# A change to a kernel

A Trainium2 kernel in Tile. Each change is traced through the code before it is run; then its result is given, and at the end why.

## The inputs

From the reference program:

~~~python
D_MODEL = 1024
BATCH = 1
SEQ = 4096
DEPTH = 1
DEC_BATCH = 8
DEC_SEQ = 1
PAST_LEN = 4096
PAGE_SIZE = 128
A_HEADS = 4
A_DK = 128
A_DV = 128
A_WIDTH = A_HEADS * A_DV
A_QKV = 3 * A_WIDTH
CONV_W = 4
CHUNK = 64
B_HEADS = 8
B_KV_HEADS = 2
B_HD = 64
B_GROUP = B_HEADS // B_KV_HEADS
B_WIDTH = B_HEADS * B_HD
B_KV_WIDTH = B_KV_HEADS * B_HD
WINDOW = 128
BLOCK = 128
ROPE_THETA = 10000.0
MIX_WIDTH = A_WIDTH + B_WIDTH
DEEPNORM_ALPHA = (2 * DEPTH) ** 0.25
DEEPNORM_BETA = (8 * DEPTH) ** -0.25
LN_EPS = 1e-5
RMS_EPS = 1e-6
L2_EPS = 1e-6
OFF_A_QKV = 0
OFF_A_Z = OFF_A_QKV + A_QKV
OFF_A_BETA = OFF_A_Z + A_WIDTH
OFF_A_DECAY = OFF_A_BETA + A_HEADS
OFF_B_Q = OFF_A_DECAY + A_HEADS
OFF_B_K = OFF_B_Q + B_WIDTH
OFF_B_V = OFF_B_K + B_KV_WIDTH
OFF_B_Z = OFF_B_V + B_KV_WIDTH
PROJ_COLS = OFF_B_Z + B_WIDTH
kernel_name = "hymba_gdn_swa_sink_decode_step"
~~~

The reference program's inputs, by name, type and shape:

~~~text
x_prompt: float32 [1, 4096, 1024]
x_sample: float32 [8, 1, 1024]
state_conv: float32 [1, 8, 3, 1536]
state_delta: float32 [1, 8, 4, 128, 128]
cache_swa_k: float32 [1, 8, 128, 2, 64]
cache_swa_v: float32 [1, 8, 128, 2, 64]
c_prompt: float32 [1, 1024]
c_sample: float32 [8, 1024]
w_ada: float32 [1, 1024, 3072]
b_ada: float32 [1, 3072]
w_in: float32 [1, 1024, 3336]
conv_w: float32 [1, 4, 1536]
a_log: float32 [1, 4]
dt_bias: float32 [1, 4]
norm_a: float32 [1, 128]
sinks: float32 [1, 8]
w_out: float32 [1, 1024, 1024]
ln_g: float32 [1, 1024]
ln_b: float32 [1, 1024]
~~~

## The kernel

This version passes the check below. Parts that the changes do not touch are left out, as marked.

~~~python
import numpy as np
import concourse.bass as bass
import concourse.tile as tile
import concourse.bacc as bacc
from concourse import mybir
from concourse.bass_utils import run_bass_kernel_spmd
from contextlib import ExitStack
F32 = mybir.dt.float32
F16 = mybir.dt.float16
BF16 = mybir.dt.bfloat16
AF = mybir.ActivationFunctionType
ALU = mybir.AluOpType
PSUM = bass.MemoryType.PSUM
DRAM = bass.MemoryType.DRAM
D = 1024
NB = 8
OFF_AZ = 1536
OFF_BD = 2048
OFF_BQ = 2056
OFF_BK = 2568
OFF_BZ = 2824
WS = 64.0
IWS = 1.0 / WS
ALPHA = 2.0 ** 0.25
# ... lines 25 to 27 left out
OUTS = ["y_prompt", "y_sample", "conv_p", "delta_p", "swa_k_p", "swa_v_p",
        "conv_s", "delta_s", "swa_k_s", "swa_v_s"]
def body(ctx, tc, I, O, seq):
    nc = tc.nc
    NS = seq // 256
    NT = seq // 128
    pe, act, dve, pool, sp = nc.tensor, nc.scalar, nc.vector, nc.gpsimd, nc.sync
    def mm(out, l, r, st=True, sp_=True):
        pe.matmul(out, l, r, start=st, stop=sp_)
    cst = ctx.enter_context(tc.tile_pool(name="cst", bufs=1))
    dr = ctx.enter_context(tc.tile_pool(name="dr", bufs=1, space=DRAM))
    cf = cst.tile([128, 704], F32, name="cf")
    sp.dma_start(cf, I["cf"])
    ident = cf[:, 0:128]
    ones = cf[:, 256:384]
    lv0 = cf[:, 384:640]
    c16 = cst.tile([128, 256], F16, name="c16")
# ... lines 45 to 47 left out
    cb = cst.tile([128, 256], BF16, name="cb")
# ... lines 49 to 54 left out
    smc = cst.tile([128, 20], F32, name="smc")
# ... lines 56 to 58 left out
    nega = cst.tile([128, 4], F32, name="nega")
# ... lines 60 to 63 left out
    shiftT = cst.tile([128, 8, 9], F32, name="shiftT")
    scaleT = cst.tile([128, 8, 9], F32, name="scaleT")
    gateT = cst.tile([128, 8, 9], F32, name="gateT")
    cols = cst.tile([128, 128], F32, name="cols")
    cw64 = cst.tile([128, 12], F32, name="cw64")
    hsT = cst.tile([128, 8, 16], F16, name="hsT")
    fS = cst.tile([128, NT, 4], F32, name="fS")
    msT = cst.tile([128, 8, 8], F32, name="msT")
    def cwj(j, blk):
        return cols[:, 24 + 12 * j + blk:25 + 12 * j + blk]
    normc = cols[:, 72:73]
    hD = dr.tile([NS, 128, 4096], F16, name="hD")
    oD = dr.tile([NT, 128, 512], F32, name="oD")
    wD = dr.tile([6, 2, 128, 1024], F16, name="wD")
    wS = dr.tile([2, 8, 128, 3584], F16, name="wS")
    bD = dr.tile([NT, 128, 512], F32, name="bD")
    D1 = [dr.tile([32, 1024], F32, name=f"D1_{i}") for i in range(2)]
    D2 = [dr.tile([32, 1024], F32, name=f"D2_{i}") for i in range(2)]
    wv = I["w_in"][0].rearrange("(k p) c -> p k c", p=128)
    av = I["w_ada"][0].rearrange("(k p) c -> p k c", p=128)
    def softplus_ops(t, x, out, shape, nm):
        ab = t.tile(shape, F32, name=nm + "ab", bufs=2)
        dve.scalar_tensor_tensor(ab, x, -1.0, x, op0=ALU.mult, op1=ALU.max)
        u = t.tile(shape, F32, name=nm + "u", bufs=2)
        act.activation(u, ab, AF.Exp, scale=-1.0)
        p = t.tile(shape, F32, name=nm + "p", bufs=2)
        dve.tensor_scalar(p, u, LOG1P[-1], None, op0=ALU.mult)
        for c in LOG1P[-2::-1]:
            dve.scalar_tensor_tensor(p, p, c, u, op0=ALU.add, op1=ALU.mult)
        dve.scalar_tensor_tensor(out, x, 0.0, p, op0=ALU.max, op1=ALU.add)
    hpx = ctx.enter_context(ExitStack())
    hp = hpx.enter_context(tc.tile_pool(name="hp", bufs=2))
    with ExitStack() as p1:
        w1a = p1.enter_context(tc.tile_pool(name="w1a", bufs=1))
        w1b = p1.enter_context(tc.tile_pool(name="w1b", bufs=1))
        wf = p1.enter_context(tc.tile_pool(name="wf", bufs=2))
        w1p = p1.enter_context(tc.tile_pool(name="w1p", bufs=1))
        stg = p1.enter_context(tc.tile_pool(name="stg", bufs=2))
        wk = p1.enter_context(tc.tile_pool(name="wk", bufs=2))
        sml = p1.enter_context(tc.tile_pool(name="sml", bufs=2))
        pga = p1.enter_context(tc.tile_pool(name="pga", bufs=1, space=PSUM))
        pxt = p1.enter_context(tc.tile_pool(name="pxt", bufs=1, space=PSUM))
        pst = p1.enter_context(tc.tile_pool(name="pst", bufs=1, space=PSUM))
        pj = p1.enter_context(tc.tile_pool(name="pj", bufs=2, space=PSUM))
        pgi = p1.enter_context(tc.tile_pool(name="pgi", bufs=3, space=PSUM))
        def tr_ps(shape, dt=F32):
            return pst.tile(shape, dt, name="tr")
        def xt_ps(shape, dt=F32):
            return pxt.tile(shape, dt, name="xt")
        def load_x(s):
            xs = []
            for a in range(2):
                x = wf.tile([128, D], F32, name="x", bufs=2)
                sp.dma_start(x, I["x_prompt"][0, s * 256 + a * 128:s * 256 + (a + 1) * 128, :])
                xs.append(x)
            return xs
        def xt_tr(xs, pools, kps=range(4)):
            out = []
            for kp, p in zip(kps, pools):
                ps = p.tile([128, 2, 256], F32, name={id(pxt): "xt", id(pj): "pj"}.get(id(p), "tr"))
                for kk in range(2):
                    k = 2 * kp + kk
                    for a in range(2):
                        pe.transpose(ps[:, kk, a * 128:(a + 1) * 128], xs[a][:, k * 128:(k + 1) * 128], ident)
                out.append(ps)
            return out
        rows = wf.tile([128, 128], F32, name="dec", bufs=2)
# ... lines 131 to 134 left out
        crow = wf.tile([9, D], F32, name="th", bufs=1)
        sp.dma_start(crow[0:1, :], I["c_prompt"])
        sp.dma_start(crow[1:9, :], I["c_sample"])
        xs_rows = wk.tile([8, D], F32, name="U", bufs=1)
# ... lines 139 to 143 left out
        cT = w1p.tile([128, 8, 9], F32, name="cT")
        dve.tensor_copy(cT, ps)
        cT16 = w1p.tile([128, 2, 8, 9], F16, name="cT16")
# ... lines 147 to 152 left out
        def gate_cols():
            part, dst, one = 2, gateT, 1.0
            for blk in range(8):
                cc = part * 8 + blk
                ps = xt_ps([128, 9])
                for hf in range(2):
                    st = stg.tile([128, 4, 256], F32, name="stg")[:, 0:2].rearrange("p a (b c) -> p (a b) c", c=128)
                    sp.dma_start(st, av[:, 4 * hf:4 * hf + 4, cc * 128:(cc + 1) * 128])
                    for k in range(4):
                        mm(ps, st[:, k, :], cT[:, 4 * hf + k, :], hf + k == 0, hf + k == 4)
                dve.tensor_scalar(dst[:, blk, :], ps, cols[:, cc:cc + 1], one, op0=ALU.add, op1=ALU.add)
                yield
        def split(dst_h, dst_l, src):
            act.activation(dst_h, src, AF.Copy, scale=WS)
            dve.scalar_tensor_tensor(dst_l, src, WS, dst_h, op0=ALU.mult, op1=ALU.subtract)
        rps = [pgi.tile([9, 512], F32, name="pgi") for _ in range(3)] + [pga.tile([9, 512], F32, name="pga")]
        nbig = [0]
        def big():
            nbig[0] += 1
            return wk.tile([128, 1024], F32, name=("Aqk", "Kd", "Vn")[nbig[0] % 3], bufs=2)
        xp = xt_tr(xs, (pj, pj, pxt, pst))
        for k in range(8):
            w16 = wk.tile([128, 2, 2, 1024], F16, name="kqv", bufs=2)
# ... lines 176 to 183 left out
        arow = wk.tile([9, 2048], F32, name="kqv", bufs=2)
# ... lines 185 to 189 left out
        ps = pgi.tile([128, 16, 9], F32, name="pgi")
# ... lines 191 to 195 left out
        ps = pgi.tile([128, 8, 8], F32, name="pgi")
        for k in range(8):
            pe.transpose(ps[:, k, :], xs_rows[:, k * 128:(k + 1) * 128], ident[0:8, 0:8])
        hs32 = wk.tile([128, 8, 8], F32, name="ut", bufs=1)
# ... lines 200 to 204 left out
        def load_w1(g):
            t = (w1a if g < 8 else w1b).tile([128, 2, 8, 128], F16, name=f"w1_{g}")
            st = big().rearrange("p (k c) -> p k c", k=8)
            sp.dma_start(st, wv[:, :, g * 128:(g + 1) * 128])
            split(t[:, 0], t[:, 1], st)
            w1[g] = t
        wbd = w1p.tile([128, 8, 16], F16, name="wbd")
        wbd32 = wk.tile([128, 8, 8], F32, name="r", bufs=1)
        def load_bd():
            sp.dma_start(wbd32, wv[:, :, OFF_BD:OFF_BD + 8])
            split(wbd[:, :, 0:8], wbd[:, :, 8:16], wbd32)
        hist = w1p.tile([128, 12, 3], F32, name="hist")
        dve.memset(hist, 0.0)
        S = w1p.tile([128, 4, 128], F32, name="S")
        dve.memset(S, 0.0)
        VTd = [w1p.tile([128, 8, 128], F32, name=f"VTd{i}") for i in range(1)]
        XE = [w1p.tile([128, 2, 4, 128], F16, name=f"XE{i}") for i in range(1)]
        XZ = [w1p.tile([128, 2, 4, 128], F16, name=f"XZ{i}") for i in range(1)]
        V64 = [w1p.tile([128, 2, 4, 64], F16, name=f"V64{i}") for i in range(1)]
        VR = [w1p.tile([128, 2, 4, 64], F16, name=f"VR{i}") for i in range(1)]
        for t in VTd + XE + XZ + V64 + VR:
            pool.memset(t, 0.0)
        def xt(s, xs, pre=()):
            hT = hp.tile([128, 2, 8, 256], F16, name="hT", bufs=2)
            for kp in range(4):
                ps = pre[kp] if kp < len(pre) else xt_tr(xs, (pxt,), (kp,))[0]
                h32 = wf.tile([128, 2, 256], F32, name="h32", bufs=2)
# ... lines 232 to 243 left out
        def front(s, hT, ahead):
# ... lines 245 to 250 left out
            bdS = sml.tile([128, 2, 16], F32, name="bdS")
            act.activation(bdS, bd, AF.Copy, scale=IWS)
            x8 = sml.tile([128, 2, 8], F32, name="x8")
            dve.tensor_add(x8, bdS[:, :, 0:8], bdS[:, :, 8:16])
            be = sml.tile([128, 2, 4], F32, name="be")
            act.activation(be, x8[:, :, 0:4], AF.Tanh, scale=0.5)
            dve.tensor_scalar(be, be, 1.0, 0.5, op0=ALU.add, op1=ALU.mult)
            xd = sml.tile([128, 2, 4], F32, name="xd")
            dve.tensor_add(xd, x8[:, :, 4:8], dtb[:, None, :].to_broadcast([128, 2, 4]))
            g = sml.tile([128, 2, 4], F32, name="g")
            softplus_ops(sml, xd, g, [128, 2, 4], "sp")
            dve.tensor_mul(g, g, nega[:, None, :].to_broadcast([128, 2, 4]))
            dve.tensor_scalar(g, g, -30000.0, None, op0=ALU.max)
            g16 = sml.tile([128, 2, 8], F16, name="g16")
# ... lines 265 to 270 left out
            G = sml.tile([128, 4, 8], F32, name="G")
# ... lines 272 to 274 left out
            eGl = sml.tile([128, 2, 4], F32, name="eGl")
            decs = []
            for c in range(2):
                dec = wf.tile([128, 4, 128], F32, name="dec", bufs=2)
                pg = pga.tile([128, 4, 128], F32, name="pga")
# ... lines 280 to 289 left out
            kqv = wk.tile([128, 8, 256], F32, name="kqv", bufs=2)
            vv = wf.tile([128, 4, 256], F32, name="vv", bufs=1)
            U = wk.tile([128, 8, 128], F32, name="U", bufs=1)
            U16 = wk.tile([128, 2, 8, 128], F16, name="U16", bufs=1)
            Aqk = wk.tile([128, 8, 128], F32, name="Aqk", bufs=2)
            Kd = wk.tile([128, 8, 128], F32, name="Kd", bufs=2)
            Vn = wk.tile([128, 8, 128], F32, name="Vn", bufs=2)
            sse = sml.tile([128, 2, 8], F32, name="sse")
            sc = sml.tile([128, 6, 8], F32, name="sc")
            junk = wf.tile([128, 128], F32, name="junk", bufs=1)
            def group(grp, dst):
                for pr in range(2):
                    b0 = grp * 4 + pr * 2
                    u = wf.tile([128, 2, 259], F32, name="u", bufs=3)
                    pool.tensor_copy(u[:, :, 0:3], hist[:, b0:b0 + 2, :])
                    ps = pj.tile([128, 2, 256], F32, name="pj")
# ... lines 306 to 321 left out
                th = wf.tile([128, 4, 256], F32, name="th", bufs=1)
# ... lines 323 to 341 left out
            for c in range(2):
                cs = slice(c * 128, (c + 1) * 128)
                for hp in range(2):
                    pa = pga.tile([128, 2, 2, 128], F32, name="pga")
# ... lines 346 to 374 left out
        def lanes(s, U):
# ... lines 376 to 380 left out
            LU = w1p.tile([128, 32, 32], F32, name="LU", bufs=1)
            for cg in range(4):
                sp.dma_start(LU[32 * cg:32 * cg + 32].rearrange("p a b -> p (a b)"), d1)
            LV = w1p.tile([128, 8, 32], F32, name="LV", bufs=1)
            dve.tensor_copy(LV.rearrange("p a b -> p (a b)"), lv0)
            lt = w1p.tile([128, 8, 32], F32, name="lt", bufs=1)
# ... lines 387 to 400 left out
            vt16 = w1p.tile([128, 2, 8, 2, 32], F16, name="vt16")
# ... lines 402 to 406 left out
        def gdn_inv(c, U16, vt, vt16):
            V = wk.tile([128, 4, 128], F32, name="V", bufs=2)
            Vo = wk.tile([128, 2, 4, 2, 32], F16, name="Vo", bufs=1)
            xe, xz, v64, vr = XE[0], XZ[0], V64[0], VR[0]
            m0 = 4 * c
            def mm3(out, l, r):
                for n, (a, b) in enumerate(P3):
                    mm(out, l(a), r(b), n == 0, n == 2)
            def sub(dst, src):
                act.activation(dst[0], src, AF.Copy)
                dve.tensor_sub(dst[1], src, dst[0])
            pb = pgi.tile([128, 4, 128], F32, name="pgi")
# ... lines 419 to 423 left out
            px = pgi.tile([128, 4, 2, 32], F32, name="pgi")
# ... lines 425 to 427 left out
            pv = pgi.tile([128, 4, 2, 32], F32, name="pgi")
# ... lines 429 to 433 left out
            pt = pgi.tile([128, 4, 128], F32, name="pgi")
# ... lines 435 to 437 left out
            p2 = pgi.tile([128, 4, 64], F32, name="pgi")
# ... lines 439 to 441 left out
            p3 = pgi.tile([128, 4, 64], F32, name="pgi")
# ... lines 443 to 446 left out
        def gdn_c(s, c, kqv, G, sc, Aqk, Kd, Vn, eGl, V):
            cs = slice(c * 128, (c + 1) * 128)
            m0 = 4 * c
            pk = pgi.tile([128, 4, 128], F32, name="pgi")
            for h in range(4):
                mm(pk[:, h, :], kqv[:, 4 + h, cs], S[:, h, :])
            r = wk.tile([128, 4, 128], F32, name="r", bufs=1)
# ... lines 454 to 456 left out
            pq = pgi.tile([128, 4, 128], F32, name="pgi")
            for h in range(4):
                mm(pq[:, h, :], kqv[:, h, cs], S[:, h, :])
            oq = wk.tile([128, 4, 128], F32, name="oq", bufs=2)
            for h in range(4):
                act.activation(oq[:, h, :], pq[:, h, :], AF.Copy, scale=G[:, 0, m0 + h:m0 + h + 1])
            pw = pgi.tile([128, 4, 128], F32, name="pgi")
            for h in range(4):
                mm(pw[:, h, :], V[:, h, :], r[:, h, :])
            ut = wk.tile([128, 4, 128], F32, name="ut", bufs=1)
            dve.tensor_mul(ut, pw, sc[:, 2, m0:m0 + 4][:, :, None].to_broadcast([128, 4, 128]))
            pS = pgi.tile([128, 4, 128], F32, name="pgi")
# ... lines 469 to 473 left out
            po = pgi.tile([128, 4, 128], F32, name="pgi")
# ... lines 475 to 478 left out
            ss = sml.tile([128, 4], F32, name="ss")
# ... lines 480 to 484 left out
        def prep(i):
            i, hf = divmod(i, 2)
            st = stg.tile([128, 4, 256], F32, name="stg")[:, 0:2].rearrange("p a (b c) -> p (a b) c", c=128)
            sp.dma_start(st, wv[:, 4 * hf:4 * hf + 4, OFF_BQ + 128 * i:OFF_BQ + 128 * i + 128])
            t = stg.tile([128, 4, 2, 256], F16, name="wt", bufs=1)
            t2 = t[:, 0:2].rearrange("p a b (c d) -> p a (b c) d", d=128)
            split(t2[:, 0], t2[:, 1], st)
            sp.dma_start(wD[i, hf], t2.rearrange("p a k c -> p (a k c)"))
        def prep_s(i):
            blk, r = divmod(i, 8)
            u, kp = divmod(r, 2)
            b = stg.tile([128, 4, 256], F32, name="stg")
# ... lines 497 to 515 left out
            t = stg.tile([128, 3, 256], F32, name="stt", bufs=1)
            def split_s(w, src):
                act.activation(w[:, :, 0], src, AF.Copy)
                pool.tensor_tensor(w[:, :, 1], src, w[:, :, 0], op=ALU.subtract)
            def diff(o, x, y):
                pool.tensor_tensor(o, x, y, op=ALU.subtract)
# ... lines 522 to 525 left out
            w = stg.tile([128, 4, 2, 256], F16, name="wt", bufs=1)
            split_s(w, b)
            sp.dma_start(wS[blk, r][:, 0:2048], w.rearrange("p a b c -> p (a b c)"))
            w = stg.tile([128, 4, 2, 256], F16, name="wt", bufs=1)
            split_s(w[:, 0:3], t)
            sp.dma_start(wS[blk, r][:, 2048:3584], w[:, 0:3].rearrange("p a b c -> p (a b c)"))
        def dec_a():
# ... lines 533 to 540 left out
            ul = dt_.tile([128, 12, 8], F32, name="ul", bufs=1)
            us = dt_.tile([128, 12, 8], F32, name="us", bufs=1)
# ... lines 543 to 549 left out
            bds = dt_.tile([8, 16], F32, name="bds", bufs=1)
            act.activation(bds, bd, AF.Copy, scale=IWS)
            bdx = dt_.tile([8, 8, 8], F32, name="bdx", bufs=1)
            b8 = dt_.tile([8, 8], F32, name="b8", bufs=1)
# ... lines 554 to 557 left out
            be = dt_.tile([128, 4, 8], F32, name="dbe", bufs=1)
            act.activation(be, rp[:, 0:4, :], AF.Tanh, scale=0.5)
            dve.tensor_scalar(be, be, 1.0, 0.5, op0=ALU.add, op1=ALU.mult)
            xd = dt_.tile([128, 4, 8], F32, name="dxd", bufs=1)
            dve.tensor_add(xd, rp[:, 4:8, :], dtb[:, :, None].to_broadcast([128, 4, 8]))
            g = dt_.tile([128, 4, 8], F32, name="dg", bufs=1)
            softplus_ops(sml, xd, g, [128, 4, 8], "dsp")
            dve.tensor_mul(g, g, nega[:, :, None].to_broadcast([128, 4, 8]))
            eg = dt_.tile([128, 4, 8], F32, name="deg", bufs=1)
            act.activation(eg, g, AF.Exp)
            yield
            crs = [wf.tile([24, 1024], F32, name="x", bufs=2) for _ in range(2)]
# ... lines 570 to 576 left out
            cbuf = dt_.tile([128, 12, 8, 3], F32, name="cbuf", bufs=1)
            act.activation(cbuf.rearrange("p a b j -> p a (b j)"), cps, AF.Copy)
            y = dt_.tile([128, 12, 8], F32, name="dy", bufs=1)
            y2 = dt_.tile([128, 12, 8], F32, name="dy2", bufs=1)
# ... lines 581 to 588 left out
            cns = [wf.tile([8, 1024], F32, name="x", bufs=2) for _ in range(2)]
# ... lines 590 to 597 left out
            sqp = dt_.tile([128, 12, 8], F32, name="dsq", bufs=1)
# ... lines 599 to 601 left out
            rn = dt_.tile([64, 2], F32, name="drn", bufs=1)
# ... lines 603 to 606 left out
            kq = dt_.tile([128, 4, 8, 2], F32, name="dkq", bufs=1)
# ... lines 608 to 610 left out
            prod = dt_.tile([128, 4, 8], F32, name="dprod", bufs=1)
# ... lines 612 to 614 left out
            qk = dt_.tile([128, 4, 8], F32, name="dqk", bufs=1)
            dve.tensor_copy(qk, qkp)
            oT = dt_.tile([128, 4, 8], F32, name="doT", bufs=1)
            yield
            for b in range(8):
                Sb = wk.tile([128, 4, 128], F32, name="Sb", bufs=1)
# ... lines 621 to 624 left out
                t1 = sml.tile([128, 4], F32, name="dt1")
                dl = sml.tile([128, 4], F32, name="ddl")
# ... lines 627 to 642 left out
            osq = dt_.tile([128, 4, 8], F32, name="dosq", bufs=1)
# ... lines 644 to 646 left out
            of = dt_.tile([32, 2], F32, name="dof", bufs=1)
# ... lines 648 to 660 left out
        def ahead(s):
            if s < NS:
                nxt[0] = xt(s, load_x(s))
# ... lines 664 to 683 left out
        hr = w1p.tile([36, 128], F32, name="hr")
        dve.tensor_copy(hr, hp_)
        sp.dma_start(O["conv_p"][0, 0].rearrange("j (a c) -> a j c", c=128), hr)
    W2 = dict(reuse_waits="tile")
    with ExitStack() as p2:
        wzp = p2.enter_context(tc.tile_pool(name="wzp", bufs=1, side="right", **W2))
        wz = wzp.tile([128, 8, 7, 2, 2, 128], F16, name="wz")
        lnp = p2.enter_context(tc.tile_pool(name="lnp", bufs=1, side="right", **W2))
        gateB = lnp.tile([128, D], F32, name="gateB")
        lng = lnp.tile([128, D], F32, name="lng")
        lnb = lnp.tile([128, D], F32, name="lnb")
        zt = lnp.tile([128, 8, 8], F32, name="ezt")
        p2a = p2.enter_context(ExitStack())
        w2a = p2a.enter_context(tc.tile_pool(name="w2a", bufs=1, **W2))
        wa = p2a.enter_context(tc.tile_pool(name="wa", bufs=2, **W2))
        wk = p2a.enter_context(tc.tile_pool(name="wk2", bufs=2, **W2))
        sml = p2a.enter_context(tc.tile_pool(name="sml2", bufs=2, **W2))
        pss_ = ExitStack()
        p2p = p2a.enter_context(pss_)
        pj = p2p.enter_context(tc.tile_pool(name="pj2", bufs=2, space=PSUM, **W2))
        ptq = p2p.enter_context(tc.tile_pool(name="ptq", bufs=1, space=PSUM, **W2))
        pss = p2p.enter_context(tc.tile_pool(name="pss", bufs=2, space=PSUM, **W2))
        pso = p2p.enter_context(tc.tile_pool(name="pso", bufs=1, space=PSUM, **W2))
        pst = p2p.enter_context(tc.tile_pool(name="pst2", bufs=2, space=PSUM, **W2))
        def tr_ps(shape, dt=F32):
            return pst.tile(shape, dt, name="tr")
        def load2(s):
            hT = hp.tile([128, 2, 8, 256], F16, name="hT", bufs=2)
            sp.dma_start(hT.rearrange("p a k t -> p (a k t)"), hD[s])
            return hT
        hTs = [load2(0)]
        wkv, wq = [w2a.tile([128, n, 2, 2, 4, 128], F16, name=nm) for n, nm in ((2, "wkv"), (4, "wq"))]
        for w, u0, n in ((wkv, 4, 2), (wq, 0, 4)):
            sp.dma_start(w.rearrange("p u f a k c -> p u f (a k c)"), wD[u0:u0 + n].rearrange("u f p x -> p u f x"))
        swam = w2a.tile([128, 256], F32, name="swam")
        sp.dma_start(swam, I["swam"])
        def rope(dst, src, cs, n, nh, t):
            cb_ = cs[0:n, None, None, 0:32].to_broadcast([n, nh, 2, 32])
            sb_ = cs[0:n, None, 32:64].to_broadcast([n, nh, 32])
            dve.tensor_mul(dst, src, cb_)
            dve.tensor_mul(t[:, :, 0, :], src[:, :, 1, :], sb_)
            dve.tensor_mul(t[:, :, 1, :], src[:, :, 0, :], sb_)
            dve.tensor_sub(dst[:, :, 0, :], dst[:, :, 0, :], t[:, :, 0, :])
            dve.tensor_add(dst[:, :, 1, :], dst[:, :, 1, :], t[:, :, 1, :])
        kv16 = {}
        def tile2(i, hT):
            a = i % 2
            ts = slice(a * 128, (a + 1) * 128)
            cs = sml.tile([128, 64], F32, name="cs")
            sp.dma_start(cs, I["rope"][i * 128:(i + 1) * 128, :])
            def prj(dst, w):
                n = 0
                for k in range(8):
                    for hi, wi in ((0, 0), (0, 1), (1, 0)):
                        mm(dst.rearrange("p (u c) -> p u c", c=128), hT[:, hi, k, ts], w[:, :, k // 4, wi, k % 4, :],
                           n == 0, n == 23)
                        n += 1
            pkv = pj.tile([128, 2, 2, 64], F32, name="pj")
            prj(pkv.rearrange("p a b c -> p (a b c)"), wkv)
            pq = pj.tile([128, 8, 2, 32], F32, name="pj")
            prj(pq.rearrange("p a b c -> p (a b c)"), wq)
            kr = wa.tile([128, 2, 2, 32], F32, name="kr", bufs=1)
            kt = wa.tile([128, 2, 2, 32], F32, name="kt", bufs=1)
            rope(kr, pkv[:, 0].rearrange("p a (b c) -> p a b c", b=2), cs, 128, 2, kt)
            v = wa.tile([128, 2, 64], F32, name="v", bufs=1)
            act.activation(v, pkv[:, 1], AF.Copy, scale=IWS)
            v16 = wa.tile([128, 2, 2, 64], F16, name="v16", bufs=4)
# ... lines 751 to 753 left out
            ks = wa.tile([128, 2, 2, 2, 64], F16, name="ks", bufs=1)
# ... lines 755 to 760 left out
            pkt = ptq.tile([128, 4, 128], F16, name="tq")
            for z in range(4):
                pe.transpose(pkt[:, z, :], ks[:, z // 2, z % 2].rearrange("p a b -> p (a b)"), id16)
            kT = wa.tile([128, 2, 2, 128], F16, name="kT", bufs=3)
            act.activation(kT.rearrange("p a b c -> p (a b) c"), pkt, AF.Copy)
            qr = wa.tile([128, 8, 2, 32], F32, name="qr", bufs=1)
            qt = wa.tile([128, 8, 2, 32], F32, name="qt", bufs=1)
            rope(qr, pq, cs, 128, 8, qt)
            qs = wa.tile([128, 8, 2, 64], F16, name="qs", bufs=1)
# ... lines 770 to 772 left out
            pqt = ptq.tile([128, 8, 128], F16, name="tq")
            for h in range(8):
                pe.transpose(pqt[:, h, :], qs[:, h].rearrange("p a b -> p (a b)"), id16)
            qT = wa.tile([128, 8, 128], F16, name="qT", bufs=2)
# ... lines 777 to 781 left out
            Sm = wk.tile([128, 8, 256], F32, name="Sm", bufs=1)
            mx = sml.tile([128, 8], F32, name="mx")
            for hq in range(4):
                pS = pss.tile([128, 2, 256], F32, name="pS")
# ... lines 786 to 798 left out
            nm = sml.tile([128, 8], F32, name="nm")
            dve.tensor_scalar(nm, mx, -1.0, None, op0=ALU.mult)
            sm_ = sml.tile([128, 8], F32, name="sm")
# ... lines 802 to 804 left out
            es = sml.tile([128, 8], F32, name="es")
# ... lines 806 to 808 left out
            ri = sml.tile([128, 8], F32, name="ri")
            dve.reciprocal(ri, sm_)
            yield
            po = pso.tile([128, 8, 64], F32, name="po")
            for h in range(8):
                kv = h // 4
                if h % 2 == 0:
# ... lines 816 to 819 left out
                    PT = wk.tile([128, 2, 2, 2, 128], F16, name="PT", bufs=2)
# ... lines 821 to 830 left out
            ob = wk.tile([128, 4, 2, 64], F32, name="ob", bufs=2)
# ... lines 832 to 834 left out
        def chan(dst, wts):
            n = len(wts)
            for j, (wh, wl, k) in enumerate(wts):
                mm(dst, wh, hsT[:, k, :], j == 0, False)
            for j, (wh, wl, k) in enumerate(wts):
                mm(dst[:, 0:8], wl, hsT[:, k, 0:8], False, j == n - 1)
        def dec_b1(T):
# ... lines 842 to 847 left out
            tl = T.tile([128, 6, 8], F32, name="etl")
            pr = T.tile([128, 6, 8], F32, name="epr")
            act.activation(tl, ps[:, :, 8:16], AF.Copy, scale=IWS)
            dve.scalar_tensor_tensor(pr, ps[:, :, 0:8], IWS, tl, op0=ALU.mult, op1=ALU.add)
            rs_ = T.tile([8, 6, 128], F32, name="ers")
# ... lines 853 to 857 left out
            cs = T.tile([8, 64], F32, name="ecs")
            sp.dma_start(cs, I["rope"][seq:seq + 1, :].to_broadcast([8, 64]))
            qr = wa.tile([8, 8, 2, 32], F32, name="qr", bufs=1)
            kr = T.tile([8, 2, 2, 32], F32, name="ekr")
            t_ = wa.tile([8, 8, 2, 32], F32, name="qt", bufs=1)
            rope(qr, rs_[:, 0:4].rearrange("p a (b c d) -> p (a b) c d", b=2, c=2), cs, 8, 8, t_)
            rope(kr, rs_[:, 4].rearrange("p (b c d) -> p b c d", b=2, c=2), cs, 8, 2, t_[:, 0:2])
            vr = T.tile([8, 128], F32, name="evr")
# ... lines 866 to 868 left out
            qv = T.tile([8, 4, 2, 64], F32, name="eqv")
# ... lines 870 to 873 left out
            Qz = T.tile([128, 576], F32, name="eQz")
# ... lines 875 to 881 left out
            kn = T.tile([128, 8], F32, name="ekn")
            dve.tensor_copy(kn, pk_)
            yield
            ps_s = pso.tile([64, 129], F32, name="po")
            Vc = T.tile([128, 8, 128], F32, name="eVc")
            for b in range(8):
                kc = T.tile([128, 128], F32, name="ekc", bufs=2)
# ... lines 889 to 892 left out
                kT = T.tile([128, 129], F32, name="ekT", bufs=2)
# ... lines 894 to 896 left out
            sk = T.tile([64, 1], F32, name="esk")
            for b in range(8):
                sp.dma_start(sk[8 * b:8 * b + 8, :], I["sinks"].rearrange("o h -> h o"))
            P = T.tile([64, 129], F32, name="eP")
            dve.tensor_scalar(P, ps_s, 0.125, None, op0=ALU.mult)
            mx = T.tile([64, 4], F32, name="emx")
# ... lines 903 to 914 left out
            PT = T.tile([128, 2, 64], F32, name="ePT")
            dve.tensor_copy(PT, ppt)
            pov = pso.tile([128, 64], F32, name="po")
            for b in range(8):
                mm(pov[:, 8 * b:8 * b + 8], Vc[:, b, :], PT[:, 0, 8 * b:8 * b + 8])
            ob = T.tile([128, 8, 8], F32, name="eob")
# ... lines 921 to 926 left out
        tiles = {}
        def start2(i):
            if i < NT:
                if i % 2 == 0 and i > 0:
                    hTs[0] = load2(i // 2)
                tiles[i] = tile2(i, hTs[0])
                next(tiles[i])
        def loadS(w, blk):
            sp.dma_start(w.rearrange("p r q a k c -> p r (q a k c)"), wS[blk].rearrange("r p x -> p r x"))
        with tc.high_priority():
            start2(0)
            start2(1)
        decp = ExitStack()
        dec = dec_b1(decp.enter_context(tc.tile_pool(name="decp", bufs=1, side="right", **W2)))
        for i in range(NT):
            next(tiles[i])
            start2(i + 2)
            next(tiles.pop(i), None)
            if i >= 2 and dec is not None:
                if next(dec, 0) == 0:
                    dec = None
                    decp.close()
            if i == 2:
                loadS(wz, 0)
                sp.dma_start(lng, I["ln_g"][0:1, :].to_broadcast([128, D]))
                sp.dma_start(lnb, I["ln_b"][0:1, :].to_broadcast([128, D]))
                for q in range(2):
                    gp = tr_ps([128, 4, 128])
                    for b in range(4):
                        mm(gp[:, b, :], gateT[:, 4 * q + b, 0:1].to_broadcast([128, 128]), ident)
                    act.activation(gateB[:, q * 512:(q + 1) * 512], gp.rearrange("p a b -> p (a b)"), AF.Copy,
                                   scale=IWS)
        for _ in dec or ():
            pass
        decp.close()
        p2a.close()
        hpx.close()
        wop = p2.enter_context(tc.tile_pool(name="wop", bufs=1, side="right", **W2))
        wo = wop.tile([128, 8, 7, 2, 2, 128], F16, name="wo")
        loadS(wo, 1)
        s2 = p2.enter_context(tc.tile_pool(name="s2", bufs=1, **W2))
        wk = p2.enter_context(tc.tile_pool(name="wk3", bufs=2, **W2))
        sml = p2.enter_context(tc.tile_pool(name="sml3", bufs=2, **W2))
        ppp = p2.enter_context(tc.tile_pool(name="ppp", bufs=6, space=PSUM, **W2))
        pst = p2.enter_context(tc.tile_pool(name="pst3", bufs=2, space=PSUM, **W2))
        B11, T3, B21, B22, T1, T2, T4 = range(7)
        def tmp():
            return s2.tile([128, 4, 128], F32, name="t", bufs=6)
        def quad():
            return s2.tile([128, 2, 4, 128], F16, name="S", bufs=8)
        def split3(src):
            q = quad()
            act.activation(q[:, 0], src, AF.Copy)
            dve.tensor_sub(q[:, 1], src, q[:, 0])
            return q
        def padd(o, x, y, sgn):
            pool.tensor_tensor(o, x, y, op=ALU.add if sgn > 0 else ALU.subtract)
        def block(W, A11, A12, A22, S, done):
            def prod(A, q):
                dst = ppp.tile([128, 512], F32, name="pp")
                n = 0
                for k in range(4):
                    for hi, wi in ((0, 0), (0, 1), (1, 0)):
                        mm(dst.rearrange("p (u c) -> p u c", c=128), A[:, hi, k, :], W[:, k // 2::2, q, wi, k % 2, :],
                           n == 0, n == 11)
                        n += 1
                return dst
            def ut():
                return s2.tile([128, 512], F32, name="u", bufs=4)
            p1 = prod(A11, B11)
            u1 = ut()
            act.activation(u1, p1, AF.Copy)
            p2 = prod(A12, B21)
            p4 = prod(A22, T4)
            p6 = prod(S[1], T2)
            u2 = ut()
            dve.tensor_add(u2, u1, p6)
            dve.tensor_add(u1, u1, p2)
            done(0, 0, u1)
            p5 = prod(S[0], T1)
            u4 = ut()
            dve.tensor_add(u4, u2, p5)
            p7 = prod(S[2], T3)
            dve.tensor_add(u2, u2, p7)
            u3 = ut()
            dve.tensor_add(u3, u2, p5)
            dve.tensor_sub(u2, u2, p4)
            done(1, 0, u2)
            done(1, 1, u3)
            p3 = prod(S[3], B22)
            dve.tensor_add(u4, u4, p3)
            done(0, 1, u4)
        def layer_norm(r, n, eps=1e-5):
            st = sml.tile([128, 2, 6], F32, name="bst")
            mv = sml.tile([128, 2], F32, name="bmv")
            for q in range(2):
                dve.bn_stats(st[0:n, q, :], r[q][0:n])
            dve.bn_aggr(mv[0:n], st[0:n])
            rs = sml.tile([128, 2], F32, name="rs")
            dve.tensor_scalar(rs[0:n, 0:1], mv[0:n, 1:2], eps, None, op0=ALU.add)
            pool.tensor_tensor(rs[0:n, 1:2], rs[0:n, 0:1], half_neg[0:n, 0:1], op=ALU.pow)
            dve.tensor_scalar(rs[0:n, 0:1], mv[0:n, 0:1], -1.0, None, op0=ALU.mult)
            for q in range(2):
                qs_ = slice(512 * q, 512 * q + 512)
                dve.scalar_tensor_tensor(r[q][0:n], r[q][0:n], rs[0:n, 0:1], lng[0:n, qs_], op0=ALU.add, op1=ALU.mult)
                act.activation(r[q][0:n], r[q][0:n], AF.Copy, scale=rs[0:n, 1:2])
                pool.tensor_tensor(r[q][0:n], r[q][0:n], lnb[0:n, qs_], op=ALU.add)
        hq = {}
        def z_sums(s):
            hT = s2.tile([128, 2, 8, 256], F16, name="hT2", bufs=1)
            sp.dma_start(hT.rearrange("p a k t -> p (a k t)"), hD[s])
            def A(t, k, hl):
                return hT[:, hl, 4 * k:4 * k + 4, 128 * t:128 * t + 128]
            t1 = tmp()
            padd(t1, A(1, 0, 0), A(1, 1, 0), 1.0)
            padd(t1, t1, A(1, 0, 1), 1.0)
            padd(t1, t1, A(1, 1, 1), 1.0)
            S1 = split3(t1)
            t2 = tmp()
            padd(t2, t1, A(0, 0, 0), -1.0)
            padd(t2, t2, A(0, 0, 1), -1.0)
            S2 = split3(t2)
            t3 = tmp()
            padd(t3, A(0, 0, 0), A(1, 0, 0), -1.0)
            padd(t3, t3, A(0, 0, 1), 1.0)
            padd(t3, t3, A(1, 0, 1), -1.0)
            S3 = split3(t3)
            padd(t2, A(0, 1, 0), t2, -1.0)
            padd(t2, t2, A(0, 1, 1), 1.0)
            S4 = split3(t2)
            hq[s] = (hT[:, :, 0:4, 0:128], hT[:, :, 4:8, 0:128], hT[:, :, 4:8, 128:256], (S1, S2, S3, S4))
        zq, oq_ = {}, {}
        def z_block(s):
            z = zq[s] = {}
            def done(t, ch, src):
                zs = z[t, ch] = wk.tile([128, 512], F32, name="zs", bufs=4)
                act.activation(zs, src, AF.Silu, scale=IWS)
            block(wz, *hq.pop(s), done)
        def load_o(s):
            o = []
            for t in range(2):
                oa = wk.tile([128, 512], F32, name="oa", bufs=2)
                sp.dma_start(oa, oD[2 * s + t])
                ob = wk.tile([128, 4, 2, 64], F32, name="ob", bufs=2)
                sp.dma_start(ob.rearrange("p j a d -> p (j a d)"), bD[2 * s + t])
                o.append((oa, ob))
            oq_[s] = o
        def mixes(s):
            z = zq.pop(s)
            m = []
            for t, (oa, ob) in enumerate(oq_.pop(s)):
                for h in range(4):
                    hs = slice(h * 128, (h + 1) * 128)
                    dve.scalar_tensor_tensor(oa[:, hs], oa[:, hs], fS[:, 2 * s + t, h:h + 1], z[t, 0][:, hs],
                                             op0=ALU.mult, op1=ALU.mult)
                dve.tensor_mul(ob, ob, z[t, 1].rearrange("p (a j d) -> p j a d", a=2, j=4))
                m.append((oa, ob.rearrange("p j a d -> p (j a d)")))
            return m
        def mix_quads(m):
            f, A = {}, {}
            for t, c in ((1, 0), (1, 1), (0, 0), (0, 1)):
                pm = tr_ps([128, 4, 128])
                for k in range(4):
                    pe.transpose(pm[:, k, :], m[t][c][:, k * 128:(k + 1) * 128], ident)
                f[t, c] = tmp()
                act.activation(f[t, c], pm, AF.Copy)
                if (t, c) != (1, 0):
                    A[t, c] = q = s2.tile([128, 2, 4, 128], F16, name="A", bufs=3)
                    act.activation(q[:, 0], pm, AF.Copy)
                    dve.tensor_sub(q[:, 1], pm, q[:, 0])
            f11, f12, f21, f22 = f[0, 0], f[0, 1], f[1, 0], f[1, 1]
            dve.tensor_add(f22, f21, f22)
            S1 = split3(f22)
            dve.tensor_sub(f21, f11, f21)
            dve.tensor_sub(f11, f22, f11)
            S2 = split3(f11)
            S3 = split3(f21)
            dve.tensor_sub(f12, f12, f11)
            return A[0, 0], A[0, 1], A[1, 1], (S1, S2, S3, split3(f12))
        def out_block(s, Q):
            x = {}
            for t in (0, 1):
                for c in range(2):
                    x[t, c] = wk.tile([128, 512], F32, name="x3", bufs=4)
                    sp.dma_start(x[t, c], I["x_prompt"][0, s * 256 + 128 * t:s * 256 + 128 * t + 128,
                                                        512 * c:512 * c + 512])
            got = []
            def done(t, ch, C):
                pool.tensor_tensor(C, C, gateB[:, 512 * ch:512 * ch + 512], op=ALU.mult)
                dve.scalar_tensor_tensor(x[t, ch], x[t, ch], ALPHA, C, op0=ALU.mult, op1=ALU.add)
                got.append((t, ch))
                if (t, 1 - ch) in got:
                    layer_norm((x[t, 0], x[t, 1]), 128)
                    for c in range(2):
                        sp.dma_start(O["y_prompt"][0, s * 256 + 128 * t:s * 256 + 128 * t + 128,
                                                   512 * c:512 * c + 512], x[t, c])
            block(wo, *Q, done)
        def dec_b2():
            def q4(W, b, qs_, rows, cols):
                return [(W[:, 2 * b + k // 2, q, 0, k % 2, cols], W[:, 2 * b + k // 2, q, 1, k % 2, cols], 4 * r + k)
                        for q, r in zip(qs_, rows) for k in range(4)]
            all_ = slice(0, 128)
            ps = tr_ps([128, 8, 16])
            for b in range(4):
                chan(ps[:, b, :], q4(wz, b, (B11, B21), (0, 1), all_))
            for b in range(4):
                for half in range(2):
                    c0 = (b % 2) * 64
                    chan(ps[64 * half:64 * half + 64, 4 + b, :],
                         q4(wz, 2 * half + b // 2, (B11, T1, B22), (0, 0, 1), slice(c0, c0 + 64)))
            tl = sml.tile([128, 8, 8], F32, name="etl2", bufs=1)
            pr = sml.tile([128, 8, 8], F32, name="epr2", bufs=1)
            act.activation(tl, ps[:, :, 8:16], AF.Copy, scale=IWS)
            dve.scalar_tensor_tensor(pr, ps[:, :, 0:8], IWS, tl, op0=ALU.mult, op1=ALU.add)
            act.activation(zt, pr, AF.Silu)
            dve.tensor_mul(msT, msT, zt)
            m16 = sml.tile([128, 8, 16], F16, name="em16", bufs=1)
            dve.tensor_copy(m16[:, :, 0:8], msT)
            dve.tensor_sub(m16[:, :, 8:16], msT, m16[:, :, 0:8])
            yield
            py = tr_ps([128, 8, 16])
            for blk in range(8):
                w = q4(wo, blk % 4, *(((B11, B21), (0, 1)) if blk < 4 else ((B11, T1, B22), (0, 0, 1))), all_)
                for j, (wh, wl, k) in enumerate(w):
                    mm(py[:, blk, :], wh, m16[:, k, :], j == 0, False)
                for j, (wh, wl, k) in enumerate(w):
                    mm(py[:, blk, 0:8], wl, m16[:, k, 0:8], False, j == len(w) - 1)
            act.activation(tl, py[:, :, 8:16], AF.Copy, scale=IWS)
            dve.scalar_tensor_tensor(tl, py[:, :, 0:8], IWS, tl, op0=ALU.mult, op1=ALU.add)
            dve.tensor_mul(tl, tl, gateT[:, :, 1:9])
            yield
            r = []
            for q in range(2):
                qsl = slice(q * 512, (q + 1) * 512)
                xr = wk.tile([8, 512], F32, name="x3", bufs=4)
                sp.dma_start(xr, I["x_sample"].rearrange("b o d -> (b o) d")[:, qsl])
                p_ = tr_ps([8, 4, 128])
                for b in range(4):
                    pe.transpose(p_[:, b, :], tl[:, 4 * q + b, :], ident)
                dve.scalar_tensor_tensor(xr, xr, ALPHA, p_.rearrange("p a b -> p (a b)"), op0=ALU.mult, op1=ALU.add)
                r.append(xr)
            layer_norm(r, 8)
            for q in range(2):
                sp.dma_start(O["y_sample"].rearrange("b o d -> (b o) d")[:, q * 512:(q + 1) * 512], r[q])
        dec = dec_b2()
        z_sums(0)
        load_o(0)
        z_block(0)
# ... lines 1175 to 1177 left out
        Q = mix_quads(m)
        for s in range(NS):
            if s + 1 < NS:
                load_o(s + 1)
# ... lines 1182 to 1185 left out
            out_block(s, Q)
            if s + 1 < NS:
                Q = mix_quads(m)
            if s >= min(1, NS - 1):
                next(dec, None)
        for _ in dec:
# ... lines 1192 to 1217 left out
def kernel(**inputs):
# ... lines 1219 to 1227 left out
    I, feed = {}, {}
    for k, v in arrays.items():
        feed[f"in_{k}_dram"] = v
        I[k] = nc.dram_tensor(f"in_{k}_dram", v.shape, mybir.dt.from_np(v.dtype), kind="ExternalInput").ap()
    O = {k: nc.dram_tensor(f"out_{k}_dram", shapes[k], F32, kind="ExternalOutput").ap() for k in OUTS}
# ... lines 1233 to 1238 left out
~~~

## The check

Each version is built for the chip and then run in the instruction-level simulator with its race detector on. The run must end, and the outputs must be finite and agree with the reference within bounds. A version can fail by a data race, a semaphore race, a deadlock, NaN or inf, wrong values, a read of memory that it has not written, or a refusal by the build. The simulator fills memory that was never written with NaN and refuses most reads of bytes that still belong to an earlier tile. Tile gives a tile its slot at its first write; tiles of one tag take their slots in the order in which the code first writes them, while other ready work may be reordered; a deadlock over slots is found when the kernel is built.

## Change 1, to the kernel above

~~~diff
--- before.py
+++ after.py
@@ -698,13 +698,12 @@
         wa = p2a.enter_context(tc.tile_pool(name="wa", bufs=2, **W2))
         wk = p2a.enter_context(tc.tile_pool(name="wk2", bufs=2, **W2))
         sml = p2a.enter_context(tc.tile_pool(name="sml2", bufs=2, **W2))
-        pss_ = ExitStack()
-        p2p = p2a.enter_context(pss_)
-        pj = p2p.enter_context(tc.tile_pool(name="pj2", bufs=2, space=PSUM, **W2))
-        ptq = p2p.enter_context(tc.tile_pool(name="ptq", bufs=1, space=PSUM, **W2))
-        pss = p2p.enter_context(tc.tile_pool(name="pss", bufs=2, space=PSUM, **W2))
-        pso = p2p.enter_context(tc.tile_pool(name="pso", bufs=1, space=PSUM, **W2))
-        pst = p2p.enter_context(tc.tile_pool(name="pst2", bufs=2, space=PSUM, **W2))
+        pst = p2.enter_context(tc.tile_pool(name="pst2", bufs=2, space=PSUM, **W2))
+        pso = p2a.enter_context(tc.tile_pool(name="pso", bufs=1, space=PSUM, **W2))
+        pss = p2a.enter_context(tc.tile_pool(name="pss", bufs=2, space=PSUM, **W2))
+        ptq = p2a.enter_context(tc.tile_pool(name="ptq", bufs=1, space=PSUM, **W2))
+        pjx = p2a.enter_context(ExitStack())
+        pj = pjx.enter_context(tc.tile_pool(name="pj2", bufs=2, space=PSUM, **W2))
         def tr_ps(shape, dt=F32):
             return pst.tile(shape, dt, name="tr")
         def load2(s):
@@ -933,49 +932,13 @@
                 next(tiles[i])
         def loadS(w, blk):
             sp.dma_start(w.rearrange("p r q a k c -> p r (q a k c)"), wS[blk].rearrange("r p x -> p r x"))
-        with tc.high_priority():
-            start2(0)
-            start2(1)
-        decp = ExitStack()
-        dec = dec_b1(decp.enter_context(tc.tile_pool(name="decp", bufs=1, side="right", **W2)))
-        for i in range(NT):
-            next(tiles[i])
-            start2(i + 2)
-            next(tiles.pop(i), None)
-            if i >= 2 and dec is not None:
-                if next(dec, 0) == 0:
-                    dec = None
-                    decp.close()
-            if i == 2:
-                loadS(wz, 0)
-                sp.dma_start(lng, I["ln_g"][0:1, :].to_broadcast([128, D]))
-                sp.dma_start(lnb, I["ln_b"][0:1, :].to_broadcast([128, D]))
-                for q in range(2):
-                    gp = tr_ps([128, 4, 128])
-                    for b in range(4):
-                        mm(gp[:, b, :], gateT[:, 4 * q + b, 0:1].to_broadcast([128, 128]), ident)
-                    act.activation(gateB[:, q * 512:(q + 1) * 512], gp.rearrange("p a b -> p (a b)"), AF.Copy,
-                                   scale=IWS)
-        for _ in dec or ():
-            pass
-        decp.close()
-        p2a.close()
-        hpx.close()
-        wop = p2.enter_context(tc.tile_pool(name="wop", bufs=1, side="right", **W2))
-        wo = wop.tile([128, 8, 7, 2, 2, 128], F16, name="wo")
-        loadS(wo, 1)
-        s2 = p2.enter_context(tc.tile_pool(name="s2", bufs=1, **W2))
-        wk = p2.enter_context(tc.tile_pool(name="wk3", bufs=2, **W2))
-        sml = p2.enter_context(tc.tile_pool(name="sml3", bufs=2, **W2))
-        ppp = p2.enter_context(tc.tile_pool(name="ppp", bufs=6, space=PSUM, **W2))
-        pst = p2.enter_context(tc.tile_pool(name="pst3", bufs=2, space=PSUM, **W2))
         B11, T3, B21, B22, T1, T2, T4 = range(7)
         def tmp():
-            return s2.tile([128, 4, 128], F32, name="t", bufs=6)
-        def quad():
-            return s2.tile([128, 2, 4, 128], F16, name="S", bufs=8)
-        def split3(src):
-            q = quad()
+            return s2.tile([128, 4, 128], F32, name="t", bufs=4)
+        def ztmp():
+            return zp.tile([128, 4, 128], F32, name="zt3", bufs=3)
+        def split3(src, pool_):
+            q = pool_.tile([128, 2, 4, 128], F16, name="S", bufs=4)
             act.activation(q[:, 0], src, AF.Copy)
             dve.tensor_sub(q[:, 1], src, q[:, 0])
             return q
@@ -992,7 +955,7 @@
                         n += 1
                 return dst
             def ut():
-                return s2.tile([128, 512], F32, name="u", bufs=4)
+                return zp.tile([128, 512], F32, name="u", bufs=4)
             p1 = prod(A11, B11)
             u1 = ut()
             act.activation(u1, p1, AF.Copy)
@@ -1033,41 +996,41 @@
                 pool.tensor_tensor(r[q][0:n], r[q][0:n], lnb[0:n, qs_], op=ALU.add)
         hq = {}
         def z_sums(s):
-            hT = s2.tile([128, 2, 8, 256], F16, name="hT2", bufs=1)
+            hT = zp.tile([128, 2, 8, 256], F16, name="hT2", bufs=1)
             sp.dma_start(hT.rearrange("p a k t -> p (a k t)"), hD[s])
             def A(t, k, hl):
                 return hT[:, hl, 4 * k:4 * k + 4, 128 * t:128 * t + 128]
-            t1 = tmp()
+            t1 = ztmp()
             padd(t1, A(1, 0, 0), A(1, 1, 0), 1.0)
             padd(t1, t1, A(1, 0, 1), 1.0)
             padd(t1, t1, A(1, 1, 1), 1.0)
-            S1 = split3(t1)
-            t2 = tmp()
+            S1 = split3(t1, zp)
+            t2 = ztmp()
             padd(t2, t1, A(0, 0, 0), -1.0)
             padd(t2, t2, A(0, 0, 1), -1.0)
-            S2 = split3(t2)
-            t3 = tmp()
+            S2 = split3(t2, zp)
+            t3 = ztmp()
             padd(t3, A(0, 0, 0), A(1, 0, 0), -1.0)
             padd(t3, t3, A(0, 0, 1), 1.0)
             padd(t3, t3, A(1, 0, 1), -1.0)
-            S3 = split3(t3)
+            S3 = split3(t3, zp)
             padd(t2, A(0, 1, 0), t2, -1.0)
             padd(t2, t2, A(0, 1, 1), 1.0)
-            S4 = split3(t2)
+            S4 = split3(t2, zp)
             hq[s] = (hT[:, :, 0:4, 0:128], hT[:, :, 4:8, 0:128], hT[:, :, 4:8, 128:256], (S1, S2, S3, S4))
         zq, oq_ = {}, {}
         def z_block(s):
             z = zq[s] = {}
             def done(t, ch, src):
-                zs = z[t, ch] = wk.tile([128, 512], F32, name="zs", bufs=4)
+                zs = z[t, ch] = zp.tile([128, 512], F32, name="zs", bufs=4)
                 act.activation(zs, src, AF.Silu, scale=IWS)
             block(wz, *hq.pop(s), done)
         def load_o(s):
             o = []
             for t in range(2):
-                oa = wk.tile([128, 512], F32, name="oa", bufs=2)
+                oa = zp.tile([128, 512], F32, name="oa", bufs=2)
                 sp.dma_start(oa, oD[2 * s + t])
-                ob = wk.tile([128, 4, 2, 64], F32, name="ob", bufs=2)
+                ob = zp.tile([128, 4, 2, 64], F32, name="ob", bufs=2)
                 sp.dma_start(ob.rearrange("p j a d -> p (j a d)"), bD[2 * s + t])
                 o.append((oa, ob))
             oq_[s] = o
@@ -1096,18 +1059,18 @@
                     dve.tensor_sub(q[:, 1], pm, q[:, 0])
             f11, f12, f21, f22 = f[0, 0], f[0, 1], f[1, 0], f[1, 1]
             dve.tensor_add(f22, f21, f22)
-            S1 = split3(f22)
+            S1 = split3(f22, s2)
             dve.tensor_sub(f21, f11, f21)
             dve.tensor_sub(f11, f22, f11)
-            S2 = split3(f11)
-            S3 = split3(f21)
+            S2 = split3(f11, s2)
+            S3 = split3(f21, s2)
             dve.tensor_sub(f12, f12, f11)
-            return A[0, 0], A[0, 1], A[1, 1], (S1, S2, S3, split3(f12))
+            return A[0, 0], A[0, 1], A[1, 1], (S1, S2, S3, split3(f12, s2))
         def out_block(s, Q):
             x = {}
             for t in (0, 1):
                 for c in range(2):
-                    x[t, c] = wk.tile([128, 512], F32, name="x3", bufs=4)
+                    x[t, c] = s2.tile([128, 512], F32, name="x3", bufs=4)
                     sp.dma_start(x[t, c], I["x_prompt"][0, s * 256 + 128 * t:s * 256 + 128 * t + 128,
                                                         512 * c:512 * c + 512])
             got = []
@@ -1158,7 +1121,7 @@
             r = []
             for q in range(2):
                 qsl = slice(q * 512, (q + 1) * 512)
-                xr = wk.tile([8, 512], F32, name="x3", bufs=4)
+                xr = s2.tile([8, 512], F32, name="x3", bufs=4)
                 sp.dma_start(xr, I["x_sample"].rearrange("b o d -> (b o) d")[:, qsl])
                 p_ = tr_ps([8, 4, 128])
                 for b in range(4):
@@ -1168,21 +1131,63 @@
             layer_norm(r, 8)
             for q in range(2):
                 sp.dma_start(O["y_sample"].rearrange("b o d -> (b o) d")[:, q * 512:(q + 1) * 512], r[q])
+        with tc.high_priority():
+            start2(0)
+            start2(1)
+        zp = None
+        decp = ExitStack()
+        dec = dec_b1(decp.enter_context(tc.tile_pool(name="decp", bufs=1, side="right", **W2)))
+        for i in range(NT):
+            next(tiles[i])
+            start2(i + 2)
+            next(tiles.pop(i), None)
+            if i >= 2 and dec is not None:
+                if next(dec, 0) == 0:
+                    dec = None
+                    decp.close()
+            if i == 2:
+                loadS(wz, 0)
+                sp.dma_start(lng, I["ln_g"][0:1, :].to_broadcast([128, D]))
+                sp.dma_start(lnb, I["ln_b"][0:1, :].to_broadcast([128, D]))
+                for q in range(2):
+                    gp = tr_ps([128, 4, 128])
+                    for b in range(4):
+                        mm(gp[:, b, :], gateT[:, 4 * q + b, 0:1].to_broadcast([128, 128]), ident)
+                    act.activation(gateB[:, q * 512:(q + 1) * 512], gp.rearrange("p a b -> p (a b)"), AF.Copy,
+                                   scale=IWS)
+            if i == max(NT - 4, 2):
+                for _ in dec or ():
+                    pass
+                decp.close()
+                dec = None
+                zp = p2.enter_context(tc.tile_pool(name="zp", bufs=1, side="right", **W2))
+                z_sums(0)
+                load_o(0)
+        pjx.close()
+        with ExitStack() as px:
+            ppp = px.enter_context(tc.tile_pool(name="ppz", bufs=2, space=PSUM, **W2))
+            z_block(0)
+        p2a.close()
+        hpx.close()
+        wop = p2.enter_context(tc.tile_pool(name="wop", bufs=1, **W2))
+        wo = wop.tile([128, 8, 7, 2, 2, 128], F16, name="wo")
+        loadS(wo, 1)
+        s2 = p2.enter_context(tc.tile_pool(name="s2", bufs=1, **W2))
+        sml = p2.enter_context(tc.tile_pool(name="sml3", bufs=2, **W2))
+        ppp = p2.enter_context(tc.tile_pool(name="ppp", bufs=6, space=PSUM, **W2))
         dec = dec_b2()
-        z_sums(0)
-        load_o(0)
-        z_block(0)
         m = mixes(0)
         if NS > 1:
             z_sums(1)
+            load_o(1)
         Q = mix_quads(m)
         for s in range(NS):
             if s + 1 < NS:
-                load_o(s + 1)
                 z_block(s + 1)
                 m = mixes(s + 1)
             if s + 2 < NS:
                 z_sums(s + 2)
+                load_o(s + 2)
             out_block(s, Q)
             if s + 1 < NS:
                 Q = mix_quads(m)
~~~

### Trace

1. The hunks, in order.
- Hunk 1: the phase-two PSUM pools are reopened as `pst` (2, on `p2`), `pso` 1, `pss` 2, `ptq` 1, and `pj` 2 on its own stack `pjx`.
- Hunk 2: the tile loop and the phase-three pools move down. `tmp` goes from 6 to 4 slots, `ztmp` is new (tag `zt3`, 3 slots in `zp`), and `split3` takes a pool, with 4 slots of tag `S` in each.
- Hunk 3: `ut` takes its tiles from `zp`, still 4 slots. The rest of `block` is unchanged.
- Hunk 4: `hT2`, `zs`, `oa` and `ob` move to `zp`.
- Hunk 5: `mix_quads` splits into `s2`, and `x3` moves to `s2`.
- Hunk 6: `xr` moves to `s2`.
- Hunk 7: at `i == max(NT - 4, 2)` the decode generator is drained, `zp` opens on the right, and `z_sums(0)` and `load_o(0)` run. After the loop `pjx` closes, `ppz` opens with `bufs=2`, and `z_block(0)` runs. Then `p2a` and `hpx` close, and `wo`, `s2`, `sml3` and `ppp` (6) open. `load_o` is issued one step earlier.

2. PSUM banks. In the loop there are 2+1+2+1+2 = 8. After `pjx.close()` there are 6, and `ppz` brings that to 8. After `p2a.close()` only `pst` holds 2, and `ppp` adds 6, giving 8 again. A `tr` tile [128,4,128] F32 is 2048 bytes, one bank. `pj` was opened last and closes first. The bank count closes.

3. Names. `block`, `z_sums` and `mixes` are defined before `zp`, `s2` and `ppp` are bound. They are closures over variables of `body`, and the first call of `z_sums` follows `zp = p2.enter_context(...)`. `z_block(0)` follows `ppp = px.enter_context(...)`. `mix_quads` follows the binding of `s2`. `wk` is no longer rebound after `p2a`, but `z_block`, `load_o`, `out_block` and `dec_b2` no longer name it. This closes.

4. The loop with seq = 4096: NT = 32, NS = 16. At i = 2 `loadS(wz, 0)` is issued. At i = 28 `for _ in dec or ()` drains the decode work and `decp.close()` runs, a second close of an empty stack if it had already ended. With `dec = None` the guard `dec is not None` keeps i = 29..31 away from it. `zp` then stands on the right side in the place of closed `decp`, next to `lnp`. `oD` comes from phase one. `load_o(0)` reads `bD[0]` and `bD[1]`, and their `ob` source tiles belong to i = 0 and 1. The store of `bD` is in left-out lines of `tile2`; only the placement before i = 28 is visible.

5. `z_sums(0)` slots. `t1`, `t2` and `t3` fill the three `zt3` slots, and S1..S4 fill the four `S` slots of `zp`. The next call, `z_sums(1)`, comes after `z_block(0)`, which reads them. No fourth `zt3` or fifth `S` is wanted while the readers are still to be written. This closes.

6. `z_block(0)` runs `block` with `ppp` = `ppz`, 2 slots of tag `pp`. How many products are alive at once?
- `p1 = prod(A11, B11)` takes slot 0, and `act.activation(u1, p1, AF.Copy)` is its only reader, so slot 0 is freed.
- `p2 = prod(A12, B21)` takes one slot. Its reader is `dve.tensor_add(u1, u1, p2)`.
- `p4 = prod(A22, T4)` takes the other. Its reader is `dve.tensor_sub(u2, u2, p4)`.
- `p6 = prod(S[1], T2)` is the fourth first write of the tag. It needs the slot of `p2` or of `p4`.

7. Can `p2` be released before `p6` is written? Its reader writes `u1` in place. The line above it is `dve.tensor_add(u2, u1, p6)`, which reads the old `u1`. So the in-place add must follow that read (write after read), and that read must follow `p6`. The release of `p2` therefore waits for `p6`.

8. Can `p4` be released before `p6`? Its reader takes `u2`, and `u2` is first written by `dve.tensor_add(u2, u1, p6)`. It also follows `p5` and `p7`. So `p4` waits for `p6` too.

9. Can reordering help? First writes of one tag keep code order: p1, p2, p4, p6. Moving `p6` ahead of `p4` is not open to the scheduler. Neither reader can go ahead of `p6` without breaking a data dependency. The cycle is p6 → slot of p2 or p4 → its reader → `u2 = u1 + p6` → p6. The old `ppp` had 6 slots, so three or more live products (p2, p4, p6, later p4, p5, p7) had room. With two there is none, and nothing about timing changes that.

10. SBUF during the overlap, in bytes: `zp` is 8192+6144+8192+8192+8192+4096+4096 = 47104. With `wz` 57344, `lnp` 12544, `hp` 16384, `w2a` 25600, `wa` 17920, `wk2` 16384, about 6400 of constants and about 830 of small tiles, the sum is near 200500. The limit is about 212992, from the roughly 208 KiB usable that the Trainium skill's SBUF page gives. It fits on the printed tiles.

11. SBUF in phase three: `wz` 57344 + `wo` 57344 + `lnp` 12544 + `zp` 47104 = 174336. `s2` is t 8192 + S 8192 + A 6144 + x3 8192 = 30720, giving 205056. Printed constants: 2816+512+512+80+16+864+512+48+256+512+256 = 6384, giving 211440. `sml3` is about 1024 padded, so about 212460. That leaves a few hundred bytes, and left-out constants could use them. The old total was 2048 lower (51200+24576 = 75776 against 77824). This is a possible refusal, not one the printed lines establish.

12. Later slots. `load_o(1)` asks for `oa` while `mix_quads(m)` still has to read the old pair; that reader needs nothing from `load_o(1)`, so the load waits and no cycle forms. `load_o(s + 2)` waits on `mix_quads` of s+1, which waits on `out_block(s)`; `out_block(s)` needs x loads of another tag, which may go ahead as ready work. `mix_quads` uses 4 `t` and 4 `S`, free again after `out_block`. These close.

13. Weighing. The slot cycle in `z_block(0)` is certain on every schedule and is found when slots are given out at build. The thin phase-three total is only a possibility. Forecast: the build reports a deadlock over tag `pp` of pool `ppz`, with `p6` waiting for `p2` or `p4`.

Verdict before the run: it deadlocks (chance of passing: 3 in 100).

### Result

The version deadlocked.

~~~text
DeadlockException: Deadlock detected!
Tile oa_25501 (needed by I-25502, InstDMACopy from kernel.py::1032) is waiting for a slot of tag 'oa' (without tag= or offset=, a tile's tag is its name) of pool 'zp' (bufs=2); all of that tag's slots are held by oa_24776, oa_24780.
Tile ob_25503 (needed by I-25504, InstDMACopy from kernel.py::1034) is waiting for a slot of tag 'ob' (without tag= or offset=, a tile's tag is its name) of pool 'zp' (bufs=2); all of that tag's slots are held by ob_24778, ob_24782.
Tile pp_25371 (needed by I-25372, InstMatmult from kernel.py::36) is waiting for a slot of tag 'pp' (without tag= or offset=, a tile's tag is its name) of pool 'ppz' (bufs=2); all of that tag's slots are held by pp_25345, pp_25358.
Tile hT2_25683 (needed by I-25684, InstDMACopy from kernel.py::1000) is waiting for a slot of tag 'hT2' (without tag= or offset=, a tile's tag is its name) of pool 'zp' (bufs=1); all of that tag's slots are held by hT2_25474.
Tile S_25480 (needed by I-25481, InstActivation from kernel.py::942) is waiting for a slot of tag 'S' (without tag= or offset=, a tile's tag is its name) of pool 'zp' (bufs=4); all of that tag's slots are held by S_24755, S_24761, S_24768, S_24773.
Tile x3_26080 (needed by I-26081, InstDMACopy from kernel.py::1074) is waiting for a slot of tag 'x3' (without tag= or offset=, a tile's tag is its name) of pool 's2' (bufs=4); all of that tag's slots are held by x3_25718, x3_25720, x3_25722, x3_25724.
If the tiles on a line above must be live at the same time, raise bufs= for their tag or give some of them another tag.
  line 1238, in kernel: with tile.TileContext(nc) as tc:
~~~

## Trying a fix

Steps 6 to 9 found it: `pp_25371` of `ppz` (`bufs=2`) is `p6`; holders `pp_25345` and `pp_25358` are `p2` and `p4`. The cure issues `p4` just before its only reader, so two slots suffice without taking more banks. The other waits follow downstream.

~~~diff
--- before.py
+++ after.py
@@ -961,5 +961,4 @@
             act.activation(u1, p1, AF.Copy)
             p2 = prod(A12, B21)
-            p4 = prod(A22, T4)
             p6 = prod(S[1], T2)
             u2 = ut()
@@ -974,4 +973,5 @@
             u3 = ut()
             dve.tensor_add(u3, u2, p5)
+            p4 = prod(A22, T4)
             dve.tensor_sub(u2, u2, p4)
             done(1, 0, u2)
~~~

The first writes become p1, p2, p6, p5, p7, p4, p3. Before p5 both p2 and p6 have their readers written; p5 and p7 are the next pair, and both are read before p4 is needed. No more than two products are live. The sums keep their order, so values stay. The remaining risk is the thin phase-three SBUF total of step 11 or a use of the closed `wk` in left-out lines. Chance of passing: 85 in 100.

The patched version passed the check.

The run confirms that `block` completes with `bufs=2` once `p4` follows `u3`, and the outputs pass; the patched version was not run on a chip. The patch cures the fault for the check and keeps the early `z_block(0)`. It gives up the earlier place of the `p4` matmuls in every call of `block`. A third `ppz` slot, its bank paid for by closing `ptq` with `pjx`, is another place.

## Why change 1 failed

The rule is the stated one: first writes within a tag keep code order, and a slot is freed only after its readers. When a reader of a product needs the result of a later product, or must follow an instruction that reads that result, the two products therefore need slots at the same time.

Before the change `block` had the same order, but its `ppp` had `bufs=6`, above the three products that this order needs at once.

On a chip. The build stops while the instructions are being ordered, so no program exists and nothing reaches a chip.

The trace in hindsight. Steps 6 to 9 decided it, and they hold, as does the 8-bank sum of step 2.

Step 11's doubt, "a possible refusal", is settled by the patched version: it keeps the same SBUF pools, 205056 bytes plus constants, and passed. The slot orders that step 12 closed also hold there; the message's `oa` and `ob` lines do not contradict it, since the old pair's readers wait for `z_block(0)`. Step 4 on `bD` and steps 10 and 11 on constants rested partly on left-out lines.

To carry over. When a PSUM pool is made smaller for code moved ahead of its old place, list all readers of each product and the in-place updates that they must follow, and at each first write count the products whose last reader cannot yet have run, with the new one added.
